# A change to a kernel

A Trainium2 kernel in raw Bass. Each change is traced through the code before it is run; then its result is given, and at the end why.

## The inputs

From the reference program:

~~~python
D_MODEL = 1024
BATCH = 1
SEQ = 512
DEPTH = 2
GRID_W = 64
CTX_LEN = 256
N_MIXERS = 3
HEAD_DIM = 64
ROPE_BASE = 10000.0
ROPE_PAIRS_PER_AXIS = HEAD_DIM // 4
Q_BLOCK = 128
NORM_EPS = 1e-6
NEG_INF = -1e30
DIFF_HEADS = D_MODEL // (2 * HEAD_DIM)
NA_HEADS = D_MODEL // HEAD_DIM
NA_KH_MAX = 8
NA_KW = 16
SWA_HEADS = D_MODEL // HEAD_DIM
SWA_KV_HEADS = SWA_HEADS // 4
SWA_WINDOW = 128
D_FF = 2816
CONV_W = 3
N_LAYERS_A = (DEPTH + N_MIXERS - 1) // N_MIXERS
N_LAYERS_B = (DEPTH + N_MIXERS - 2) // N_MIXERS
N_LAYERS_C = (DEPTH + N_MIXERS - 3) // N_MIXERS
DEPTH_2 = 1
CHUNK = 64
F_TINY = 1e-30
DN_HEADS = 4
DN_DK = 128
DN_DV = 128
DN_QK = DN_HEADS * DN_DK
DN_V = DN_HEADS * DN_DV
CONV_K = 3
HG_HEADS = 4
HG_DK = 128
HG_DV = 128
HG_K = HG_HEADS * HG_DK
HG_V = HG_HEADS * HG_DV
N_GROUPS = 4
EXPERTS_PER_GROUP = 8
N_EXPERTS = N_GROUPS * EXPERTS_PER_GROUP
TOP_K_IN_GROUP = 2
D_EXPERT = D_MODEL // 2
MOE_BLOCK = 128
N_IN = sum(IN_SIZES)
F32 = jnp.float32
def setup_inputs(seed=0):
    out = dict(first_inputs(seed))
    for name, value in second_inputs(seed + 1).items():
        if name != "x":
            out[name + "_2"] = value
    return out
def setup_inputs(seed=0):
    import zlib
    import numpy as np
    out = dict(_drawn_inputs(seed))
    spreads = {}
    factors = {'ffn_conv_b': 2.927,
     'ctx_2': 6.583,
     'c_ctx_2': 8.0,
     'b_ada_2': 2.958,
     'g_mix_2': 7.435,
     'g_ffn_2': 4.584,
     'g_final_2': 7.38,
     'dn_norm_g_2': 8.0,
     'hg_norm_g_2': 8.0,
     'b_router_grp_2': 37.717,
     'b_router_exp_2': 43.872}
    for name, (base, spread) in spreads.items():
        noise = np.random.default_rng([zlib.crc32(name.encode()), seed]).standard_normal(out[name].shape)
        drawn = base * np.exp(spread * noise) if base else spread * noise
        out[name] = jnp.asarray(drawn.astype(out[name].dtype))
    for name, factor in factors.items():
        out[name] = (out[name] * factor).astype(out[name].dtype)
    return out
~~~

## The kernel

This version passes the check below. Parts that the changes do not touch are left out, as marked.

~~~python
from contextlib import ExitStack, contextmanager
import concourse.bass as bass
import numpy as np
from concourse import mybir
from concourse.alu_op_type import AluOpType as ALU
ACT = mybir.ActivationFunctionType
F32 = mybir.dt.float32
FR = mybir.dt.float32r
U32 = mybir.dt.uint32
I32 = mybir.dt.int32
AX_X = mybir.AxisListType.X
P = 128
D = 1024
KD = D // P
TX, TC = 512, 256
TT = TX + TC
NTX, NTC = TX // P, TC // P
NT = NTX + NTC
GRID_W = 64
# ... lines 20 to 23 left out
EPS = 1e-6
NEG = -1e30
LAM_INIT = 0.8 - 0.6 * float(np.exp(-0.3 * 0))
# ... lines 27 to 29 left out
HEADS = 4
DNQKV = 3 * HEADS * P
C_Z_DN = DNQKV
C_BA = C_Z_DN + HEADS * P
C_HQ = C_BA + 16
C_HF = C_HQ + HEADS * P
C_HI = C_HF + 2 * HEADS * P
C_Z_HG = C_HI + HEADS * P
# ... lines 38 to 42 left out
DE = D // 2
KE = DE // P
TOPK = 2
# ... lines 46 to 63 left out
ROWS = {}
# ... lines 65 to 82 left out
        at, k = CONST[name]
# ... lines 84 to 103 left out
    row = (t // GRID_W).astype(np.float32)[:, None] * inv[None]
    col = (t % GRID_W).astype(np.float32)[:, None] * inv[None]
# ... lines 106 to 120 left out
class Core:
    def __init__(self, nc):
        self.nc, self.n, self.fresh, self.spent, self.place = nc, 0, [], [], {}
    def sem(self, name):
        self.n += 1
        self.fresh.append(self.nc.alloc_semaphore(f"{name}_{self.n}"))
        return self.fresh[-1]
    def sb(self, ctx, name, shape, dt=F32):
        self.n += 1
        t = ctx.enter_context(self.nc.sbuf_tensor(f"{name}_{self.n}", shape, dt))
        self.place[t.name] = self.nc.sbuf_base - 4 * int(np.prod(shape[1:]))
        return t
    def lo(self, t):
        self.n += 1
        return self.nc.alloc_sbuf_tensor_at(f"lo_{self.n}", list(t.shape), FR, offset=self.place[t.name])
    def ps(self, ctx, name, shape, dt=F32):
        self.n += 1
        return ctx.enter_context(self.nc.psum_tensor(f"{name}_{self.n}", shape, dt))
    def const(self, name):
        at, k = CONST[name]
        return self.consts[:, at:at + k]
    def vec(self, name, i=0, k=None):
        at, n = VECS[name]
        return self.vecs[:, at + i:at + i + (n if k is None else k)]
    def row(self, name):
        at, k = ROWS[name]
        return self.rows[:, at:at + k]
    @contextmanager
    def block(self):
        mine, self.fresh = self.fresh, []
        for spent in self.spent:
            self.nc.gpsimd.sem_clear(spent)
        with self.nc.Block() as block:
            yield block
        for spent in self.spent:
            self.nc.release_semaphore(spent)
        self.spent = mine
def at(i, k=1):
    return bass.ds(i, k)
def products(nc, out, left, right, start, stop):
    nc.tensor.matmul(out, left[0], right[0], start=start, stop=False)
    nc.tensor.matmul(out, left[0], right[1], start=False, stop=False)
# ... lines 163 to 188 stand in the diff
        wt = [K.sb(ctx, f"ada_w{u}", [P, KD, G]) for u in range(U)]
        wh = [K.sb(ctx, f"ada_w_hi{u}", [P, KD, G], FR) for u in range(U)]
        wl = [K.lo(t) for t in wt]
        cond = K.sb(ctx, "ada_cond", [P, KD, 2])
        both = K.sb(ctx, "ada_both", [P, KD, 4], FR)
        row = K.sb(ctx, "ada_row", [4, 6 * D])
        acc = K.ps(ctx, "ada_acc", [P, U, G])
        turned = K.ps(ctx, "ada_turned", [P, 6 * KD, 4])
        w_full, w_hi, w_split, acc_full, acc_free = (
            [K.sem("ada_" + n) for _ in range(U)] for n in ("w_full", "w_hi", "w_split", "acc_full", "acc_free"))
        laid, columns, also_loaded = K.sem("ada_laid"), K.sem("ada_columns"), K.sem("ada_also")
        block = ctx.enter_context(K.block())
        @block.sync
        def _(sp):
            with sp.Fori(0, n_groups // U) as it:
                for u in range(U):
                    sp.wait_ge(acc_full[u], it + 1)
                    sp.dma_start(wt[u][:], wv[:, :, at((it * U + u) * G, G)]).then_inc(w_full[u], 16)
        @block.tensor
        def _(pe):
            for u in range(U):
                pe.sem_inc(acc_full[u], 1)
            pe.wait_ge(laid, 1)
            with pe.Fori(0, n_groups // U) as it:
                for u in range(U):
                    pe.wait_ge(w_split[u], it + 1)
                    pe.wait_ge(acc_free[u], it + 1)
                    for c in range(KD):
                        nc.tensor.matmul(acc[0:4, u, :], both[:, c, :], wh[u][:, c, :], start=(c == 0), stop=False)
                        last = nc.tensor.matmul(acc[0:4, u, :], both[:, c, :], wl[u][:, c, :], start=False, stop=(c == KD - 1))
# ... lines 219 to 231 stand in the diff
                act.wait_ge(w_full[u], it * 16 + 16)
                nc.scalar.copy(wh[u][:], wt[u][:]).then_inc(w_hi[u], 1)
            def round_of(it, more):
                for u in range(U):
                    if u + 1 < U:
                        hi_weights(it, u + 1)
                    elif more:
                        hi_weights(it + 1, 0)
                    act.wait_ge(acc_full[u], it + 2)
                    nc.scalar.copy(row[:, at((it * U + u) * G, G)], acc[0:4, u, :]).then_inc(acc_free[u], 1)
            hi_weights(0, 0)
# ... lines 243 to 250 stand in the diff
                                  K.cond[:].rearrange("p (b s c) -> p b s c", b=2, s=2)[:, pair])
            dve.drain()
            nc.vector.tensor_copy(both[:, :, 0:2], cond[:])
            dve.drain()
            nc.vector.tensor_tensor(both[:, :, 2:4], cond[:], both[:, :, 0:2].bitcast(F32), ALU.subtract).then_inc(laid, 1)
            with dve.Fori(0, n_groups // U) as it:
                for u in range(U):
                    dve.wait_ge(w_hi[u], it + 1)
                    lo_of(nc.vector, wl[u][:], wt[u][:], wh[u][:]).then_inc(w_split[u], 1)
            dve.wait_ge(columns, 1)
            for s in range(2):
                nc.vector.tensor_tensor(K.mod[:, s, :], turned[:].rearrange("p n s -> p s n")[:, s], K.vec(bias), ALU.add)
# ... lines 263 to 266 left out
def norm(K, src, dst, weight, scale_at, shift_at, mod=True):
    nc = K.nc
    T = TX
    parts = ((0, 0, TX),)
    ones = K.const("ones")
    with ExitStack() as ctx:
        rstd = K.sb(ctx, "rstd", [P, T])
        gain = K.sb(ctx, "gain", [P, 2, KD])
# ... lines 275 to 278 left out
        block = ctx.enter_context(K.block())
        @block.scalar
        def _(act):
            for c in range(KD):
                nc.scalar.activation(squares[:, c, 0:T], src[:, c, 0:T], ACT.Square).then_inc(sq, 1)
# ... lines 284 to 295 left out
        def _(pe):
            for c in range(KD):
                pe.wait_ge(sq, c + 1)
                for s, a, b in parts:
                    last = nc.tensor.matmul(ss[:, a:b], ones, squares[:, c, a:b], start=(c == 0), stop=(c == KD - 1))
            last.then_inc(summed, 1)
# ... lines 302 to 318 left out
class Normed:
    def __init__(self, K, ctx, weight, scale_at, shift_at, ctx_tokens, by_column=False):
        self.K, self.weight, self.scale_at, self.shift_at, self.by_column = K, weight, scale_at, shift_at, by_column
# ... lines 322 to 324 left out
        self.hi = K.sb(ctx, "normed_hi", [P, KD, self.T], FR)
        self.lo = K.lo(self.h)
        self.parts = (self.hi, self.lo)
        self.rstd = K.sb(ctx, "rstd", [P, self.T])
        self.gain = K.sb(ctx, "gain", [P, 2, KD])
        self.squared, self.summed, self.inv, self.root, self.gained, self.scaled, self.shifted, self.hi_ready, self.ready = (
            K.sem("normed_" + n) for n in ("squared", "summed", "inv", "root", "gained", "scaled", "shifted", "hi", "ready"))
# ... lines 332 to 354 left out
        for s, _, _ in self.spans:
# ... lines 356 to 367 left out
    def vector(self, dve, sums):
        nc = self.K.nc
        dve.wait_ge(self.summed, 1)
        nc.vector.tensor_scalar(self.rstd[:], sums[:, 0:self.T], 1.0 / D, EPS, ALU.mult, ALU.add)
# ... lines 372 to 376 left out
        for c in range(KD):
            if c + 2 < KD:
                self.scale(c + 2).then_inc(self.scaled, 1)
            dve.wait_ge(self.shifted, c + 1)
# ... lines 381 to 390 stand in the diff
        wl = [K.lo(t) for t in wt]
        acc = K.ps(ctx, "feat_acc", [P, 2, 1024])
        sums = K.ps(ctx, "feat_norm", [P, 1024])
        w_full, w_hi, w_split, acc_full, acc_free = (
            [K.sem("feat_" + n) for _ in range(2)] for n in ("w_full", "w_hi", "w_split", "acc_full", "acc_free"))
# ... lines 396 to 405 stand in the diff
                for u in range(2):
                    dve.wait_ge(w_full[u], it * 16 + 16)
                    nc.vector.tensor_copy(wh[u][:], wt[u][:]).then_inc(w_hi[u], 1)
                    dve.wait_ge(w_hi[u], it + 1)
                    lo_of(nc.vector, wl[u][:], wt[u][:], wh[u][:]).then_inc(w_split[u], 1)
            if first:
                first.gains(dve)
            split(0)
            if first:
                first.vector(dve, sums)
            with dve.Fori(0, n_chunks // 2 - 1) as it:
                split(it + 1)
        @block.tensor
        def _(pe):
# ... lines 420 to 423 left out
            with pe.Fori(0, n_chunks // 2) as it:
                for u in range(2):
                    pe.wait_ge(w_split[u], it + 1)
                    pe.wait_ge(acc_free[u], it + 1)
                    for c in range(KD):
                        if first and u == 0:
                            pe.wait_ge(first.ready, c + 1)
# ... lines 431 to 435 left out
        def _(act):
            for u in range(2):
                act.sem_inc(acc_free[u], 1)
            if first:
                first.squares(act)
                first.scalar(act)
            with act.Fori(0, n_chunks // 2) as it:
                for u in range(2):
                    act.wait_ge(acc_full[u], it + 2)
                    evac(it * 2 + u, acc[:, u:u + 1, 0:tok]).then_inc(acc_free[u], 1)
def token_rows(K, h, w, col0, n_cols, tiles, dst):
    nc = K.nc
    G = 256
    wv = w.rearrange("(c p) n -> p c n", p=P)
    with ExitStack() as ctx:
        wt = [K.sb(ctx, f"tok_w{u}", [P, KD, G]) for u in range(2)]
        wh = [K.sb(ctx, f"tok_w_hi{u}", [P, KD, G], FR) for u in range(2)]
        wl = [K.lo(t) for t in wt]
        acc = K.ps(ctx, "tok_acc", [P, tiles, 512])
        w_full, w_hi, w_split = ([K.sem("tok_" + n) for _ in range(2)] for n in ("w_full", "w_hi", "w_split"))
        acc_full, acc_free = ([K.sem("tok_" + n) for _ in range(tiles)] for n in ("acc_full", "acc_free"))
        block = ctx.enter_context(K.block())
        @block.sync
        def _(sp):
            with sp.Fori(0, n_cols // G // 2) as it:
                for u in range(2):
                    sp.wait_ge(acc_full[tiles - 1], it * 2 + u + 1)
                    sp.dma_start(wt[u][:], wv[:, :, at((it * 2 + u) * G + col0, G)]).then_inc(w_full[u], 16)
        @block.vector
        def _(dve):
            with dve.Fori(0, n_cols // G // 2) as it:
                for u in range(2):
                    dve.wait_ge(w_full[u], it * 16 + 16)
                    nc.vector.tensor_copy(wh[u][:], wt[u][:]).then_inc(w_hi[u], 1)
                    dve.wait_ge(w_hi[u], it + 1)
                    lo_of(nc.vector, wl[u][:], wt[u][:], wh[u][:]).then_inc(w_split[u], 1)
# ... lines 472 to 484 left out
        def _(act):
            for t in range(tiles):
                act.sem_inc(acc_free[t], 1)
            with act.Fori(0, n_cols // G // 2) as it:
                for u in range(2):
                    for t in range(tiles):
                        act.wait_ge(acc_full[t], it * 2 + u + (1 if t < tiles - 1 else 3))
                        nc.scalar.copy(dst[:, t, at((it * 2 + u) * G, G)], acc[:, t, 0:G]).then_inc(acc_free[t], 1)
def rope(K, qk, n_chunks):
    nc = K.nc
    with ExitStack() as ctx:
        turned = [K.sb(ctx, f"turned{u}", [P, 1, TX]) for u in range(2)]
        acc = K.ps(ctx, "rope_acc", [P, 2, TX])
        acc_full = [K.sem("rope_full") for _ in range(2)]
        acc_free = [K.sem("rope_free") for _ in range(2)]
        sin = K.const("sin").unsqueeze(1)
        cos = K.const("cos").unsqueeze(1)
        block = ctx.enter_context(K.block())
        @block.tensor
        def _(pe):
            with pe.Fori(0, n_chunks // 2) as it:
                for u in range(2):
                    pe.wait_ge(acc_free[u], it + 1)
                    nc.tensor.matmul(acc[:, u, :], K.const("rot"), qk[:, at(it * 2 + u), 0:TX],
                                     start=True, stop=True).then_inc(acc_full[u], 1)
        @block.vector
        def _(dve):
            for u in range(2):
                dve.sem_inc(acc_free[u], 1)
            with dve.Fori(0, n_chunks // 2) as it:
                for u in range(2):
# ... lines 516 to 520 left out
                    nc.vector.tensor_tensor(part, part, turned[u][:], ALU.add).then_inc(acc_free[u], 1)
def residual(K, src, w, gate_at, tok):
    nc = K.nc
    wv = w.rearrange("(c p) n -> p c n", p=P)
    parts = ((0, 0, TX), (1, TX, TT)) if tok == TT else ((0, 0, tok),)
    with ExitStack() as ctx:
        hi = K.sb(ctx, "res_hi", [P, KD, tok], FR)
        lo = K.lo(src)
        wt = [K.sb(ctx, f"res_w{u}", [P, KD, P]) for u in range(2)]
        wh = [K.sb(ctx, f"res_w_hi{u}", [P, KD, P], FR) for u in range(2)]
        wl = [K.lo(t) for t in wt]
# ... lines 532 to 538 stand in the diff
            with sp.Fori(0, KD // 2) as it:
                for u in range(2):
                    sp.wait_ge(acc_full[u], it + 1)
                    sp.dma_start(wt[u][:], wv[:, :, at((it * 2 + u) * P, P)]).then_inc(w_full[u], 16)
        @block.scalar
        def _(act):
            with act.Fori(0, KD // 2) as it:
                for u in range(2):
                    act.wait_ge(w_full[u], it * 16 + 16)
# ... lines 548 to 556 stand in the diff
                    lo_of(nc.gpsimd, wl[u][:], wt[u][:], wh[u][:]).then_inc(w_split[u], 1)
        @block.tensor
        def _(pe):
            for u in range(2):
                pe.sem_inc(acc_full[u], 1)
            with pe.Fori(0, KD // 2) as it:
                for u in range(2):
                    pe.wait_ge(w_split[u], it + 1)
# ... lines 565 to 571 stand in the diff
                    last.then_inc(acc_full[u], 1)
        @block.vector
        def _(dve):
            for u in range(2):
# ... lines 576 to 584 stand in the diff
                    dve.wait_ge(acc_full[u], it + 2)
                    for s, a, b in parts:
                        last = nc.vector.scalar_tensor_tensor(
                            K.x[:, at(n), a:b], acc[:, u:u + 1, a:b], K.mod[:, s, at(n + gate_at)],
                            K.x[:, at(n), a:b], ALU.mult, ALU.add)
                    last.then_inc(acc_free[u], 1)
def ffn(K, first, w_up, w_down, counts, taps, bias, gate_at, tok):
# ... lines 592 to 594 left out
    parts = ((0, 0, TX), (1, TX, TT)) if tok == TT else ((0, 0, tok),)
# ... lines 596 to 603 left out
    with ExitStack() as ctx:
        wt = [K.sb(ctx, f"up_w{u}", [P, KD, 2, P]) for u in range(2)]
        wh = [K.sb(ctx, f"up_w_hi{u}", [P, KD, 2, P], FR) for u in range(2)]
        wl = [K.lo(t) for t in wt]
# ... lines 608 to 614 left out
        acc = K.ps(ctx, "ffn_acc", [P, 2, 2, 1024])
        sums = acc[:, 1, 1, :]
        up_full, up_hi, up_split, down_full, down_hi, down_split, acc_full, acc_free, mid, tapped, silu, out = (
# ... lines 618 to 621 left out
        block = ctx.enter_context(K.block())
# ... lines 623 to 649 left out
        def _(pool):
            for p, n0, count, v0 in pieces:
                with pool.Fori(0, count // 2) as it:
                    for u in range(2):
                        pool.wait_ge(up_hi[u], it + (n0 // 2 + 1))
                        lo_of(nc.gpsimd, wl[u][:], wt[u][:], wh[u][:]).then_inc(up_split[u], 1)
                with pool.Fori(0, DOWN) as it:
                    for u in range(2):
                        pool.wait_ge(down_hi[u], it + (p * DOWN + 1))
                        lo_of(nc.gpsimd, dl[u][:, 0:count, :], dt[u][:, 0:count, :], dh[u][:, 0:count, :]).then_inc(down_split[u], 1)
# ... lines 660 to 765 left out
def head_norm(K, src, chunks, tok, dst, a, eps, gain):
    nc = K.nc
    parts = ((0, TX), (TX, TT)) if tok == TT else ((0, tok),)
    pick, ident = K.const("pick"), K.const("ident")
    with ExitStack() as ctx:
# ... lines 771 to 773 left out
        spread = K.ps(ctx, "hn_spread", [P, 2, 1024])
        sq_full, summed, inv, root, spread_full, done = (
            K.sem("hn_" + n) for n in ("sq", "summed", "inv", "root", "spread", "done"))
        block = ctx.enter_context(K.block())
        @block.scalar
        def _(act):
            for n in range(chunks):
                if n >= 2:
                    act.wait_ge(summed, n - 1)
                nc.scalar.activation(sq[:, n % 2, :], src[:, n, 0:tok], ACT.Square).then_inc(sq_full, 1)
            act.wait_ge(inv, 1)
            nc.scalar.activation(rstd[:], rstd[:], ACT.Sqrt).then_inc(root, 1)
        @block.tensor
        def _(pe):
# ... lines 788 to 794 left out
            for n in range(chunks):
                if n >= 2:
                    pe.wait_ge(done, n - 1)
                for p, q in parts:
                    last = nc.tensor.matmul(spread[:, n % 2, p:q], ident[0:chunks, n:n + 1].broadcast_to([chunks, P]), rstd[:, p:q],
# ... lines 800 to 802 left out
        def _(dve):
            dve.wait_ge(summed, chunks)
            nc.vector.tensor_scalar(rstd[:], ss[0:chunks, 0:tok], a, eps, ALU.mult, ALU.add)
            dve.drain()
# ... lines 807 to 813 stand in the diff
    nc = K.nc
    scale = HD ** -0.5
    NQ = NT if diff else NTX
# ... lines 817 to 819 left out
    with ExitStack() as ctx:
        qs = [K.sb(ctx, f"att_q{u}", [P, 1, TQ]) for u in range(2)]
        ks = [K.sb(ctx, f"att_k{u}", [P, 1, TT]) for u in range(2)]
        vs = [K.sb(ctx, f"att_v{u}", [P, NT, P]) for u in range(2)]
        prob = K.sb(ctx, "prob", [P, 2, 2, TT])
# ... lines 825 to 832 left out
        S = K.ps(ctx, "scores", [P, 2, 3 * 512])
# ... lines 834 to 842 left out
        block = ctx.enter_context(K.block())
        @block.gpsimd
        def _(pool):
            with pool.Fori(0, 4) as it:
                for u in range(2):
                    hh = it * 2 + u
                    pool.wait_ge(pv, hh + 1)
                    nc.gpsimd.tensor_copy(qs[u][:], q[:, at(hh), :])
                    nc.gpsimd.tensor_copy(ks[u][:], k[:, at(hh), :])
                    nc.gpsimd.tensor_copy(vs[u][:], v[:, :, at(hh * P, P)])
                    pool.drain()
                    pool.sem_inc(staged[u], 1)
# ... lines 855 to 1015 left out
        def _(act):
# ... lines 1017 to 1024 left out
            def exps(g, qt):
# ... lines 1026 to 1028 left out
                for j in range(2):
                    if qt < NTX:
                        src = S[:, b, j * TX:(j + 1) * TX] if diff else sb_[:, b, j, :]
# ... lines 1032 to 1049 left out
            def pairs(it, more):
                for u in range(2):
# ... lines 1052 to 1058 left out
                    nc.scalar.copy(o[:, at(hh), 0:TQ], tp[:, 0:TQ].unsqueeze(1)).then_inc(t_out, 1)
            exps(0, 0)
            with act.Fori(0, 3) as it:
                pairs(it, True)
            pairs(3, False)
def first_block(K, io):
    nc = K.nc
# ... lines 1066 to 1089 stand in the diff
        with ExitStack() as ctx:
            h = Normed(K, ctx, f"norm_ffn{i}", 32, 24, i == 0)
            ffn(K, h, io["ffn_up"][i], io["ffn_down"][i], ((8, 8, 6), (12, 10))[i],
                f"conv{i}", f"conv_b{i}", 40, tok)
# ... lines 1094 to 1096 left out
def dn_inputs(K, first, w, dst):
    nc = K.nc
    wv = w.rearrange("(c p) n -> p c n", p=P)
    parts = ((0, TX), (TX, TT))
    tap0 = VECS["dn_conv"][0]
    n_chunks = DNQKV // P
    h = first.parts
    with ExitStack() as ctx:
        wt = [K.sb(ctx, f"dni_w{u}", [P, KD, P]) for u in range(2)]
        wh = [K.sb(ctx, f"dni_w_hi{u}", [P, KD, P], FR) for u in range(2)]
        wl = [K.lo(t) for t in wt]
        conv = K.sb(ctx, "dni_conv", [P, 2, TT])
        acc = K.ps(ctx, "dni_acc", [P, 2, 1024])
        sums = K.ps(ctx, "dni_norm", [P, 1024])
        w_full = [K.sem("dni_w_full") for _ in range(2)]
        acc_full = [K.sem("dni_acc_full") for _ in range(2)]
        mid = [K.sem("dni_mid") for _ in range(2)]
        acc_free = [K.sem("dni_acc_free") for _ in range(2)]
        out = [K.sem("dni_out") for _ in range(2)]
        w_hi, w_split = ([K.sem("dni_" + n) for _ in range(2)] for n in ("w_hi", "w_split"))
        block = ctx.enter_context(K.block())
        @block.sync
        def _(sp):
            with sp.Fori(0, n_chunks // 2) as it:
                for u in range(2):
                    sp.wait_ge(acc_full[u], it + 1)
                    sp.dma_start(wt[u][:], wv[:, :, at((it * 2 + u) * P, P)]).then_inc(w_full[u], 16)
        @block.gpsimd
        def _(pool):
            with pool.Fori(0, n_chunks // 2) as it:
                for u in range(2):
                    pool.wait_ge(w_hi[u], it + 1)
                    lo_of(nc.gpsimd, wl[u][:], wt[u][:], wh[u][:]).then_inc(w_split[u], 1)
# ... lines 1130 to 1191 left out
        wt = K.sb(ctx, "ba_w", [P, KD, 16])
        wh = K.sb(ctx, "ba_w_hi", [P, KD, 16], FR)
        wl = K.lo(wt)
        y, e, l = (K.sb(ctx, "ba_" + n, [P, NT, 8]) for n in "yel")
        rate = K.sb(ctx, "rate", [P, 8])
        acc = K.ps(ctx, "ba_acc", [P, NT, 16])
        w_full, w_split, summed, biased, exped, done = (
            K.sem("ba_" + n) for n in ("w", "split", "summed", "biased", "exped", "done"))
        block = ctx.enter_context(K.block())
        @block.sync
        def _(sp):
            sp.dma_start(wt[:], w[:, C_BA:C_BA + 16].rearrange("(c p) n -> p c n", p=P)).then_inc(w_full, 16)
        @block.tensor
        def _(pe):
            pe.wait_ge(w_split, 1)
            for t in range(NT):
                for c in range(KD):
                    last = products(nc, acc[:, t, :], [a[:, c, t * P:(t + 1) * P] for a in h], (wh[:, c, :], wl[:, c, :]),
                                    c == 0, c == KD - 1)
            last.then_inc(summed, 1)
# ... lines 1212 to 1229 left out
        def _(act):
            act.wait_ge(biased, 1)
            nc.scalar.activation(e[:], e[:], ACT.Exp)
            nc.scalar.activation(rate[:], K.row("a_log"), ACT.Exp)
            act.drain()
            nc.scalar.activation(l[:], e[:], ACT.Ln, bias=1.0)
            act.drain()
            act.sem_inc(exped, 1)
            nc.scalar.activation(beta[:], beta[:], ACT.Sigmoid).then_inc(done, 1)
            act.wait_ge(done, 1)
# ... lines 1240 to 1244 left out
def deltanet(K, qkv, beta, g, o):
# ... lines 1246 to 1253 left out
    with ExitStack() as ctx:
# ... lines 1255 to 1257 left out
        gx, bx, dt, egc, AT, T, U, Pm, Kb = (
            K.sb(ctx, "dn_" + n, [P, NS, P]) for n in ("gx", "bx", "dt", "egc", "AT", "T", "U", "Pm", "Kb"))
# ... lines 1260 to 1262 left out
        S = K.sb(ctx, "dn_S", [P, 2, 2, P])
        vn = K.sb(ctx, "dn_vn", [P, 2, 2, P])
        B = K.ps(ctx, "dn_banks", [P, 8, 512])
# ... lines 1266 to 1268 left out
        qk = B[:, 6, :].rearrange("p (c i) -> p c i", c=NTX)
# ... lines 1270 to 1275 left out
        block = ctx.enter_context(K.block())
# ... lines 1277 to 1516 left out
    both = lambda t: t[:].unsqueeze(1).broadcast_to([P, 2, HEADS * P])
# ... lines 1518 to 1523 left out
        block = ctx.enter_context(K.block())
# ... lines 1525 to 1568 left out
        def _(pool):
            pool.wait_ge(bound, 1)
            for t in range(NT):
                pool.wait_ge(sig, t + 1)
                nc.gpsimd.tensor_tensor(halves(k[:, t, :]), halves(k[:, t, :]), both(oml), ALU.mult)
            pool.drain()
def hgrn(K, q, fi, kk, o):
# ... lines 1576 to 1582 left out
    with ExitStack() as ctx:
# ... lines 1584 to 1589 left out
        S = ekd[:].rearrange("p (d t) i -> p d t i", d=2)
        E, ql = (K.sb(ctx, "hg_" + n, [P, 2, TX]) for n in ("E", "ql"))
        kl = ks[:, 0:2 * NTX, :].rearrange("p (u c) i -> p u (c i)", u=2)
        B = K.ps(ctx, "hg_banks", [P, 8, 512])
        span = lambda lo, n: B[:, lo:lo + n, :].rearrange("p b n -> p (b n)").rearrange("p (s i) -> p s i", i=P)
        staged, sums, taken, weighed, ds_ready, states, o_ready, o_out, head_done = (
            K.sem("hg_" + n) for n in ("staged", "sums", "taken", "weighed", "ds", "states", "o", "o_out", "head_done"))
        diff, e_ready, q_ready, k_ready, a_ready, seen, a_out = (
            K.sem("hg_" + n) for n in ("diff", "e", "ql", "kl", "att", "seen", "att_out"))
        block = ctx.enter_context(K.block())
# ... lines 1600 to 1738 left out
def times(K, a, b, hi, lo):
    nc = K.nc
    with ExitStack() as ctx:
        ready, hi_ready = K.sem("times_ready"), K.sem("times_hi")
# ... lines 1743 to 1762 stand in the diff
def merge(K, h, w_in, dn, w_dn, hg, w_hg, m):
    nc = K.nc
    gv = w_in[:, C_GATE:C_GATE + 2 * D].rearrange("(c p) (s n) -> p c s n", p=P, s=2)
    bv = [w.rearrange("(c p) n -> p c n", p=P) for w in (w_dn, w_hg)]
    src = (dn, hg)
    with ExitStack() as ctx:
        wg = [K.sb(ctx, f"gate_w{u}", [P, KD, 2, P]) for u in range(2)]
        wb = [K.sb(ctx, f"branch_w{u}", [P, 2, HEADS, P]) for u in range(2)]
        wgh = [K.sb(ctx, f"gate_w_hi{u}", [P, KD, 2, P], FR) for u in range(2)]
        wbh = [K.sb(ctx, f"branch_w_hi{u}", [P, 2, HEADS, P], FR) for u in range(2)]
        wgl, wbl = ([K.lo(t) for t in w] for w in (wg, wb))
        sig = K.sb(ctx, "gate_sig", [P, 2, 2, TX])
        acc = K.ps(ctx, "merge_acc", [P, 2, 4, TX])
        w_full, w_hi, w_split, acc_full, sig_full, out = (
            [K.sem("mrg_" + n) for _ in range(2)] for n in ("w_full", "w_hi", "w_split", "acc_full", "sig_full", "out"))
        block = ctx.enter_context(K.block())
        @block.sync
        def _(sp):
            with sp.Fori(0, KD // 2) as it:
                for u in range(2):
                    cols = at((it * 2 + u) * P, P)
                    sp.wait_ge(acc_full[u], it + 1)
                    for s in range(2):
                        sp.dma_start(wg[u][:, :, s, :], gv[:, :, s, cols]).then_inc(w_full[u], 16)
                        sp.dma_start(wb[u][:, s], bv[s][:, :, cols]).then_inc(w_full[u], 16)
        @block.gpsimd
        def _(pool):
            with pool.Fori(0, KD // 2) as it:
                for u in range(2):
                    pool.wait_ge(w_hi[u], it + 1)
                    lo_of(nc.gpsimd, wgl[u][:], wg[u][:], wgh[u][:])
                    lo_of(nc.gpsimd, wbl[u][:], wb[u][:], wbh[u][:])
                    pool.drain()
                    pool.sem_inc(w_split[u], 1)
# ... lines 1797 to 1832 left out
        def _(dve):
            for u in range(2):
                dve.sem_inc(out[u], 1)
            with dve.Fori(0, KD // 2) as it:
                for u in range(2):
                    dve.wait_ge(sig_full[u], it + 1)
                    nc.vector.tensor_tensor(sig[:, u], sig[:, u], acc[:, u, 2:4, :], ALU.mult)
                    dve.drain()
                    nc.vector.tensor_tensor(m[:, at(it * 2 + u), :], sig[:, u, 0:1, :], sig[:, u, 1:2, :], ALU.add).then_inc(out[u], 1)
# ... lines 1842 to 1846 left out
        rows = K.sb(ctx, "h_rows", [P, 2, D])
# ... lines 1848 to 1875 left out
        block = ctx.enter_context(K.block())
# ... lines 1877 to 2054 left out
def experts(K, w_gate, w_up, w_down, h_rows, y_rows, slots, blocks):
    nc = K.nc
    ident = K.const("ident")
    ORDER = (("gate", 0), ("up", 0), ("gate", 1), ("up", 1), ("down", 0), ("down", 1))
    HALVES = 2 * len(ORDER)
    RING = 4
# ... lines 2061 to 2064 left out
        wt = {k: K.sb(ctx, f"exp_{k[0]}{k[1]}", [P, KD * DE]) for k in ORDER}
        wl = {k: K.lo(wt[k]) for k in ORDER}
        wh = [K.sb(ctx, f"exp_hi{r}", [P, half_cols], FR) for r in range(RING)]
        idx = K.sb(ctx, "exp_idx", [P, 1], U32)
        xr = K.sb(ctx, "exp_x", [P, D])
        xh, xl = ([K.sb(ctx, f"exp_x{n}{u}", [P, KD * P], FR) for u in range(2)] for n in ("hi", "lo"))
        hid = [K.sb(ctx, f"exp_hid{u}", [P, DE]) for u in range(2)]
        hh, hl = (K.sb(ctx, f"exp_hid_{n}", [P, DE], FR) for n in ("hi", "lo"))
# ... lines 2073 to 2082 left out
        block = ctx.enter_context(K.block())
# ... lines 2084 to 2254 left out
def combine(K, gate, dest, y_rows):
    nc = K.nc
    ident = K.const("ident")
    with ExitStack() as ctx:
        rows = K.sb(ctx, "cmb_rows", [P, TOPK, NTX, D])
# ... lines 2260 to 2263 left out
        block = ctx.enter_context(K.block())
        @block.gpsimd
        def _(pool):
            for t in range(NTX):
                for k in range(TOPK):
                    nc.gpsimd.indirect_dma_start(out=rows[:, k, t, :], out_offset=None, in_=y_rows,
                                                 in_offset=bass.IndirectOffsetOnAxis(ap=dest[:, k, t:t + 1], axis=0)).then_inc(got[t], 16)
# ... lines 2271 to 2284 left out
        def _(pe):
            pe.wait_ge(summed, NTX)
            for n in range(KD):
                if n >= 2:
                    pe.wait_ge(out, n - 1)
                for t in range(NTX):
                    last = nc.tensor.transpose(tp[:, n % 2, 0, t * P:(t + 1) * P], f[:, t, n * P:(n + 1) * P], ident)
                last.then_inc(turned, 1)
# ... lines 2293 to 2302 stand in the diff
            with ExitStack() as proj:
# ... lines 2304 to 2338 stand in the diff
    h_rows = nc.dram_tensor("h_rows", (TX, D), F32, kind="Internal").ap()
    table = nc.dram_tensor("slot_table", (NBLK * MB, 1), F32, kind="Internal").ap()
    y_rows = nc.dram_tensor("y_rows", (NBLK * MB, D), F32, kind="Internal").ap()
    with ExitStack() as ctx:
# ... lines 2343 to 2346 left out
        with ExitStack() as rt:
            h = K.sb(rt, "ffn_h", [P, KD, TX])
            norm(K, K.x, h, "norm_ffn2", 32, 24)
            route(K, h, io["w_router"], h_rows, table, gate, dest, slots, blocks)
# ... lines 2351 to 2356 left out
        def _(dve):
            K.nc.vector.tensor_copy(K.x[:, 0:HEADS, 0:TX], o[:])
            dve.drain()
# ... lines 2360 to 2362 left out
        def _(dve):
            K.nc.vector.tensor_copy(K.x[:, :, 0:TX], t[:, :, 0:TX])
            dve.drain()
# ... lines 2366 to 2370 left out
        def _(sp):
            sp.dma_start(out.rearrange("(c p) t -> p c t", p=P), K.x[:, :, 0:TX]).then_inc(stored, 16)
            sp.wait_ge(stored, 16)
def program(nc, io, out, upto=None):
    with ExitStack() as whole:
        K = Core(nc)
        K.upto = upto
        K.x = K.sb(whole, "x", [P, KD, TT])
        K.consts = K.sb(whole, "consts", [P, N_CONST])
        K.vecs = K.sb(whole, "vecs", [P, N_VEC])
        K.rows = K.sb(whole, "rows", [P, N_ROW])
# ... lines 2382 to 2400 stand in the diff
    taps = lambda a: rows(a)
    vec = {
        "c": f["c"], "c_ctx": f["c_ctx"], "c2": f["c_2"], "c_ctx2": f["c_ctx_2"],
        "ada_b0": f["ada_b"][0], "ada_b1": f["ada_b"][1], "ada_b2": f["b_ada_2"],
# ... lines 2405 to 2409 left out
        "subln": f["a_subln"], "dn_norm": f["dn_norm_g_2"], "hg_norm": f["hg_norm_g_2"],
# ... lines 2411 to 2426 left out
    out["rows"] = np.tile(np.concatenate([line[n].reshape(-1) for n in ROWS])[None], (P, 1))
# ... lines 2428 to 2431 left out
def kernel(**inputs):
# ... lines 2433 to 2436 left out
    io = {k: nc.dram_tensor(f"in_{k}", a.shape, mybir.dt.from_np(a.dtype), kind="ExternalInput").ap()
# ... lines 2438 to 2442 left out
~~~

## The check

Each version is built for the chip and then run in the instruction-level simulator with its race detector on. The run must end, and the outputs must be finite and agree with the reference within bounds. A version can fail by a data race, a semaphore race, a deadlock, NaN or inf, wrong values, a read of memory that it has not written, or a refusal by the build. The simulator fills memory that was never written with NaN and refuses most reads of bytes that still belong to an earlier tile. The race detector takes semaphore waits and drains, with what follows from them, as order. Queue order serves between TensorE's matmuls and transposes, except in the row-tile case below; on another engine it does not order a compute instruction's write after an earlier compute instruction's read, whatever the distance. It also counts as data races, when nothing orders them, two engines on one PSUM bank and 32-partition quadrant, reads included; two matmuls from different row tiles of one tiling mode into one bank and quadrant; and two Pool instructions in which different Q7 cores both read or both write the same 16 partitions, the cores being counted from each operand's start partition. A wait on an engine's compute instruction covers its earlier compute instructions. Most reads of SBUF or PSUM bytes last written under another tensor's name are refused, padding included.

## Change 1, to the kernel above

~~~diff
--- before.py
+++ after.py
@@ -163,26 +163,29 @@
     return nc.tensor.matmul(out, left[1], right[0], start=False, stop=stop)
 def lo_of(engine, lo, value, hi):
     return engine.tensor_tensor(lo, value, hi.bitcast(F32), ALU.subtract)
-def load_all(K, consts, vecs, rows):
+def load_vectors(K, vecs):
     nc = K.nc
     loaded, siluc = K.sem("loaded"), K.sem("siluc")
     with K.block() as block:
         @block.sync
         def _(sp):
-            sp.dma_start(K.consts[:], consts).then_inc(loaded, 16)
             sp.dma_start(K.vecs[:], vecs).then_inc(loaded, 16)
-            sp.dma_start(K.rows[:], rows).then_inc(loaded, 16)
-            sp.wait_ge(loaded, 48)
+            sp.wait_ge(loaded, 16)
         @block.scalar
         def _(act):
-            act.wait_ge(loaded, 48)
+            act.wait_ge(loaded, 16)
             nc.scalar.activation(K.cond[:], K.vec("c", 0, 4 * KD), ACT.Silu).then_inc(siluc, 1)
             act.wait_ge(siluc, 1)
+        @block.vector
+        def _(dve):
+            dve.wait_ge(loaded, 16)
+            nc.vector.tensor_scalar(K.subln[:], K.vec("subln"), 1.0 - LAM_INIT, None, ALU.mult)
+            dve.drain()
 def ada(K, w, bias, pair, also):
     nc = K.nc
-    G = 512
+    G = 256
     n_groups = 6 * D // G
-    U = 3
+    U = 4
     wv = w.rearrange("(c p) n -> p c n", p=P)
     ident = K.const("ident")
     with ExitStack() as ctx:
@@ -219,13 +222,15 @@
                     last.then_inc(acc_full[u], 1)
             for u in range(U):
                 pe.wait_ge(acc_free[u], n_groups // U + 1)
+            if also:
+                pe.wait_ge(also_loaded, 16 * len(also))
             for n in range(6 * KD):
                 last = nc.tensor.transpose(turned[:, n, :], row[:, n * P:(n + 1) * P], ident[0:4, 0:4])
             last.then_inc(columns, 1)
         @block.scalar
         def _(act):
-            if also:
-                act.dma_start(also[0], also[1].rearrange("(c p) t -> p c t", p=P)).then_inc(also_loaded, 16)
+            for dst, src in also:
+                act.dma_start(dst, src).then_inc(also_loaded, 16)
             for u in range(U):
                 act.sem_inc(acc_free[u], 1)
             def hi_weights(it, u):
@@ -243,8 +248,6 @@
             with act.Fori(0, n_groups // U - 1) as it:
                 round_of(it, True)
             round_of(n_groups // U - 1, False)
-            if also:
-                act.wait_ge(also_loaded, 16)
         @block.vector
         def _(dve):
             nc.vector.tensor_copy(cond[:].rearrange("p c s -> p s c"),
@@ -381,10 +384,11 @@
             nc.vector.tensor_copy(self.hi[:, c, :], self.h[:, c, :]).then_inc(self.hi_ready, 1)
             dve.wait_ge(self.hi_ready, c + 1)
             lo_of(nc.vector, self.lo[:, c, :], self.h[:, c, :], self.hi[:, c, :]).then_inc(self.ready, 1)
-def features(K, h, w, col0, n_chunks, tok, evac, first=None):
+def features(K, h, w, segments, tok, evac, first=None):
     nc = K.nc
     wv = w.rearrange("(c p) n -> p c n", p=P)
     parts = ((0, TX), (TX, TT)) if tok == TT else ((0, tok),)
+    n_chunks = sum(n for _, n in segments)
     with ExitStack() as ctx:
         wt = [K.sb(ctx, f"feat_w{u}", [P, KD, P]) for u in range(2)]
         wh = [K.sb(ctx, f"feat_w_hi{u}", [P, KD, P], FR) for u in range(2)]
@@ -396,10 +400,13 @@
         block = ctx.enter_context(K.block())
         @block.sync
         def _(sp):
-            with sp.Fori(0, n_chunks // 2) as it:
-                for u in range(2):
-                    sp.wait_ge(acc_full[u], it + 1)
-                    sp.dma_start(wt[u][:], wv[:, :, at((it * 2 + u) * P + col0, P)]).then_inc(w_full[u], 16)
+            visits = 0
+            for col0, n in segments:
+                with sp.Fori(0, n // 2) as it:
+                    for u in range(2):
+                        sp.wait_ge(acc_full[u], it + (visits + 1))
+                        sp.dma_start(wt[u][:], wv[:, :, at((it * 2 + u) * P + col0, P)]).then_inc(w_full[u], 16)
+                visits += n // 2
         @block.vector
         def _(dve):
             def split(it):
@@ -532,7 +539,7 @@
         acc = K.ps(ctx, "res_acc", [P, 2, 1024])
         w_full, w_hi, w_split, acc_full, acc_free = (
             [K.sem("res_" + n) for _ in range(2)] for n in ("w_full", "w_hi", "w_split", "acc_full", "acc_free"))
-        hi_ready, even, odd = (K.sem("res_src_" + n) for n in ("hi", "even", "odd"))
+        hi_ready, src_split = (K.sem("res_src_" + n) for n in ("hi", "split"))
         block = ctx.enter_context(K.block())
         @block.sync
         def _(sp):
@@ -548,9 +555,6 @@
                     nc.scalar.copy(wh[u][:], wt[u][:]).then_inc(w_hi[u], 1)
         @block.gpsimd
         def _(pool):
-            for c in range(1, KD, 2):
-                pool.wait_ge(hi_ready, c + 1)
-                lo_of(nc.gpsimd, lo[:, c, 0:tok], src[:, c, 0:tok], hi[:, c, :]).then_inc(odd, 1)
             with pool.Fori(0, KD // 2) as it:
                 for u in range(2):
                     pool.wait_ge(w_hi[u], it + 1)
@@ -565,7 +569,7 @@
                     pe.wait_ge(acc_free[u], it + 1)
                     for c in range(KD):
                         if u == 0:
-                            pe.wait_ge(odd if c % 2 else even, c // 2 + 1)
+                            pe.wait_ge(src_split, c + 1)
                         for _, a, b in parts:
                             last = products(nc, acc[:, u, a:b], (wh[u][:, c, :], wl[u][:, c, :]),
                                             (hi[:, c, a:b], lo[:, c, a:b]), c == 0, c == KD - 1)
@@ -576,9 +580,8 @@
                 dve.sem_inc(acc_free[u], 1)
             for c in range(KD):
                 nc.vector.tensor_copy(hi[:, c, :], src[:, c, 0:tok]).then_inc(hi_ready, 1)
-                if c % 2 == 0:
-                    dve.wait_ge(hi_ready, c + 1)
-                    lo_of(nc.vector, lo[:, c, 0:tok], src[:, c, 0:tok], hi[:, c, :]).then_inc(even, 1)
+                dve.wait_ge(hi_ready, c + 1)
+                lo_of(nc.vector, lo[:, c, 0:tok], src[:, c, 0:tok], hi[:, c, :]).then_inc(src_split, 1)
             with dve.Fori(0, KD // 2) as it:
                 for u in range(2):
                     n = it * 2 + u
@@ -807,7 +810,7 @@
             nc.vector.reciprocal(rstd[:], rstd[:]).then_inc(inv, 1)
             for n in range(chunks):
                 dve.wait_ge(spread_full, n + 1)
-                nc.vector.scalar_tensor_tensor(dst[:, n, 0:tok], src[:, n, 0:tok], gain, spread[:, n % 2, 0:tok],
+                nc.vector.scalar_tensor_tensor(dst[:, n, 0:tok], src[:, n, 0:tok], gain[n], spread[:, n % 2, 0:tok],
                                                ALU.mult, ALU.mult).then_inc(done, 1)
             dve.drain()
 def attention(K, q, k, v, o, diff, bias_rows):
@@ -1066,24 +1069,30 @@
     for i in range(2):
         kind = "a" if i == 0 else "b"
         tok = TT if i == 0 else TX
-        ada(K, io["ada_w"][i], f"ada_b{i}", 0, (K.x[:], io["xT"]) if i == 0 else None)
+        start = ((K.x[:], io["xT"].rearrange("(c p) t -> p c t", p=P)), (K.consts[:], io["consts"]), (K.rows[:], io["rows"]))
+        ada(K, io["ada_w"][i], f"ada_b{i}", 0, start if i == 0 else ())
         with ExitStack() as ctx:
-            q = K.sb(ctx, "q", [P, KD, tok])
-            k = K.sb(ctx, "k", [P, KD, TT])
+            if i == 0:
+                qk = K.sb(ctx, "qk", [P, 2 * KD, TT])
+                q, k = qk[:, 0:KD, :], qk[:, KD:2 * KD, :]
+            else:
+                q, k = K.sb(ctx, "q", [P, KD, tok]), K.sb(ctx, "k", [P, KD, TT])
             v = K.sb(ctx, "v", [P, NT, D])
             w = io[kind + "_wqkv"][0]
             with ExitStack() as proj:
                 h = Normed(K, proj, f"norm_mix{i}", 8, 0, True)
-                features(K, h.parts, w, 0, KD, tok, lambda n, sums: nc.scalar.copy(q[:, at(n), :], sums), first=h)
-                features(K, h.parts, w, D, KD, TT, lambda n, sums: nc.scalar.copy(k[:, at(n), :], sums))
+                if i == 0:
+                    features(K, h.parts, w, ((0, 2 * KD),), TT, lambda n, sums: nc.scalar.copy(qk[:, at(n), :], sums), first=h)
+                else:
+                    features(K, h.parts, w, ((0, KD),), tok, lambda n, sums: nc.scalar.copy(q[:, at(n), :], sums), first=h)
+                    features(K, h.parts, w, ((D, KD),), TT, lambda n, sums: nc.scalar.copy(k[:, at(n), :], sums))
                 token_rows(K, h.parts, w, 2 * D, D, NT, v)
-            o = K.sb(ctx, "o", [P, KD, TT])
+            o = K.sb(ctx, "o", [P, KD, tok])
             if i == 0:
-                rope(K, q, KD)
-                rope(K, k, KD)
+                rope(K, qk, 2 * KD)
             attention(K, q, k, v, o, i == 0, io["bias_rows"])
             if i == 0:
-                head_norm(K, o, KD, tok, o, 1.0 / P, EPS, K.subln[:])
+                head_norm(K, o, KD, tok, o, 1.0 / P, EPS, [K.subln[:]] * KD)
             residual(K, o, io[kind + "_wo"][0], 16, tok)
         if K.upto == f"mix{i}":
             return
@@ -1743,20 +1752,20 @@
         block = ctx.enter_context(K.block())
         @block.vector
         def _(dve):
-            for c in range(HEADS):
+            for c in range(2 * HEADS):
                 nc.vector.tensor_tensor(a[:, c, :], a[:, c, :], b[:, c, :], ALU.mult).then_inc(ready, 1)
-            for c in range(0, HEADS, 2):
+            for c in range(0, 2 * HEADS, 2):
                 dve.wait_ge(hi_ready, c + 1)
                 lo_of(nc.vector, lo[:, c, :], a[:, c, :], hi[:, c, :])
             dve.drain()
         @block.scalar
         def _(act):
-            for c in range(HEADS):
+            for c in range(2 * HEADS):
                 act.wait_ge(ready, c + 1)
                 nc.scalar.copy(hi[:, c, :], a[:, c, :]).then_inc(hi_ready, 1)
         @block.gpsimd
         def _(pool):
-            for c in range(1, HEADS, 2):
+            for c in range(1, 2 * HEADS, 2):
                 pool.wait_ge(hi_ready, c + 1)
                 lo_of(nc.gpsimd, lo[:, c, :], a[:, c, :], hi[:, c, :])
             pool.drain()
@@ -2293,10 +2302,11 @@
 def second_block(K, io):
     nc = K.nc
     w_in = io["w_in_2"][0]
-    ada(K, io["w_ada_2"][0], "ada_b2", 1, (K.x[:, :, TX:TT], io["ctx2T"]))
+    ada(K, io["w_ada_2"][0], "ada_b2", 1, [(K.x[:, :, TX:TT], io["ctx2T"].rearrange("(c p) t -> p c t", p=P))])
     normed = lambda ctx, *how: Normed(K, ctx, "norm_mix2", 8, 0, *how)
     with ExitStack() as ctx:
-        odn = K.sb(ctx, "odn", [P, HEADS, TX])
+        o = K.sb(ctx, "branches", [P, 2 * HEADS, TX])
+        odn, ohg = o[:, 0:HEADS, :], o[:, HEADS:2 * HEADS, :]
         with ExitStack() as dn:
             qkv = K.sb(dn, "dn_qkv", [P, 3 * HEADS, TT])
             beta, g = (K.sb(dn, n, [P, NT, 8]) for n in ("dn_beta", "dn_g"))
@@ -2304,35 +2314,30 @@
                 h = normed(proj, True)
                 dn_inputs(K, h, w_in, qkv)
                 dn_gates(K, h.parts, w_in, beta, g)
-            head_norm(K, qkv[:, 0:HEADS, :], HEADS, TX, qkv[:, 0:HEADS, :], 1.0, EPS, P ** -0.5)
-            head_norm(K, qkv[:, HEADS:2 * HEADS, :], HEADS, TT, qkv[:, HEADS:2 * HEADS, :], 1.0, EPS, 1.0)
+            head_norm(K, qkv, 2 * HEADS, TT, qkv, 1.0, EPS, [P ** -0.5] * HEADS + [1.0] * HEADS)
             deltanet(K, qkv, beta, g, odn)
-        ohg = K.sb(ctx, "ohg", [P, HEADS, TX])
         with ExitStack() as hg:
             fi = K.sb(hg, "hg_fi", [P, NT, 3 * HEADS * P])
             q = K.sb(hg, "hg_qs", [P, HEADS, TX])
             with ExitStack() as proj:
                 h = normed(proj, True, True)
-                features(K, h.parts, w_in, C_HQ, HEADS, TX,
+                features(K, h.parts, w_in, ((C_HQ, HEADS),), TX,
                          lambda n, sums: nc.scalar.activation(q[:, at(n), :], sums, ACT.Silu), first=h)
                 token_rows(K, h.parts, w_in, C_HF, 3 * HEADS * P, NT, fi)
             kk = K.sb(hg, "hg_kk", [P, NT, 2 * HEADS * P])
             hg_gates(K, fi, kk)
             hgrn(K, q, fi, kk, ohg)
         h = normed(ctx, False)
-        parts = []
-        for col, o, gain in ((C_Z_DN, odn, "dn_norm"), (C_Z_HG, ohg, "hg_norm")):
-            hi = K.sb(ctx, "branch_hi", [P, HEADS, TX], FR)
-            with ExitStack() as gating:
-                z = K.sb(gating, "z", [P, HEADS, TX])
-                features(K, h.parts, w_in, col, HEADS, TX,
-                         lambda n, sums: nc.scalar.activation(z[:, at(n), :], sums, ACT.Silu), first=None if parts else h)
-                head_norm(K, o, HEADS, TX, o, 1.0 / P, EPS, K.vec(gain))
-                lo = K.lo(o)
-                times(K, o, z, hi, lo)
-            parts.append((hi, lo))
+        hi, lo = K.sb(ctx, "branches_hi", [P, 2 * HEADS, TX], FR), K.lo(o)
+        with ExitStack() as gating:
+            z = K.sb(gating, "z", [P, 2 * HEADS, TX])
+            features(K, h.parts, w_in, ((C_Z_DN, HEADS), (C_Z_HG, HEADS)), TX,
+                     lambda n, sums: nc.scalar.activation(z[:, at(n), :], sums, ACT.Silu), first=h)
+            head_norm(K, o, 2 * HEADS, TX, o, 1.0 / P, EPS, [K.vec("dn_norm")] * HEADS + [K.vec("hg_norm")] * HEADS)
+            times(K, o, z, hi, lo)
+        dn, hg = ([t[:, b * HEADS:(b + 1) * HEADS, :] for t in (hi, lo)] for b in range(2))
         m = K.sb(ctx, "merged", [P, KD, TX])
-        merge(K, h.parts, w_in, parts[0], io["w_br_dn_2"][0], parts[1], io["w_br_hg_2"][0], m)
+        merge(K, h.parts, w_in, dn, io["w_br_dn_2"][0], hg, io["w_br_hg_2"][0], m)
         residual(K, m, io["w_out_2"][0], 16, TX)
     if K.upto == "smix":
         return
@@ -2382,19 +2387,11 @@
         K.cond = K.sb(whole, "cond", [P, 4 * KD])
         K.mod = K.sb(whole, "mod", [P, 2, 48])
         K.subln = K.sb(whole, "subln", [P, 1])
-        load_all(K, io["consts"], io["vecs"], io["rows"])
-        scaled_subln(K)
+        load_vectors(K, io["vecs"])
         first_block(K, io)
         if upto is None or upto[0] == 's':
             second_block(K, io)
         store(K, out)
-def scaled_subln(K):
-    nc = K.nc
-    with K.block() as block:
-        @block.vector
-        def _(dve):
-            nc.vector.tensor_scalar(K.subln[:], K.vec("subln"), 1.0 - LAM_INIT, None, ALU.mult)
-            dve.drain()
 def layout(inputs):
     f = {k: np.asarray(v) for k, v in inputs.items()}
     rows = lambda a: np.ascontiguousarray(a).reshape(-1, P)
~~~

### Trace

1. Hunks in order.
   - `load_all` becomes `load_vectors`: only `K.vecs` is loaded (`loaded` to 16), and DVE computes `K.subln` there.
   - `ada`: `G` 512 to 256, `U` 3 to 4. This reaches `wt`, `wh`, `wl`, PSUM `acc` [P, U, G] and five semaphore families.
   - `ada`: `also` becomes a sequence of DMAs, and the wait on `also_loaded` moves from ACT to PE.
   - `features`: `segments` replaces `col0, n_chunks`.
   - `residual`: the Pool half of the source split moves to DVE; `src_split` replaces `even`, `odd`.
   - `head_norm`: `gain[n]`.
   - `first_block`: joint `qk`, one rope, `o` of width `tok`.
   - `times`: 8 chunks. `second_block`: joint `branches`, joint key/query norm, joint z.
   - `program`: `scaled_subln` removed.

2. `load_vectors`. ACT and DVE both `wait_ge(loaded, 16)` after one DMA of 16, so the full count means landed data. ACT reads `vecs` into `cond`; DVE reads `vecs` into `subln`. Two SBUF reads and separate destinations leave nothing to order. `dve.drain()` ends the DVE part.

3. Who now writes `K.consts` and `K.rows`? The three-entry `start` tuple, in the first `ada`. PE's first use of `ident` is the transpose, after `pe.wait_ge(also_loaded, 16 * len(also))`, that is 48. Three DMAs share the semaphore, but 48 is the sum of all increments, so no partial count can satisfy it. In `second_block` the list has one entry and the wait is 16; for i = 1 it is `()` and no wait is emitted. DVE's bias is `K.vec(bias)`, loaded in step 2. `columns` follows PE's wait, so K.x is also covered. Closed.

4. `ada` counts: `n_groups` = 6144 // 256 = 24, and 24 // 4 = 6 trips. Column `(it * U + u) * G` ends at 23 * 256 + 256 = 6144, inside `row`. Weight buffers were 3 * 16 KiB twice and become 4 * 8 KiB twice, a decrease. ACT's loop runs five trips plus `round_of(5, False)`, and the last `acc_free[u]` is 7 = `n_groups // U + 1`. No hang from counts.

5. `ada` PSUM. `acc = K.ps(ctx, "ada_acc", [P, U, G])` was [P, 3, 512] fp32: 2048 bytes per u, one bank each. It is now [P, 4, 256]: 1024 bytes per u. From a bank boundary, u = 0 takes bytes 0–1023 and u = 1 bytes 1024–2047 of one bank; u = 2 and u = 3 share the next. Four 1 KiB slices cannot occupy four banks contiguously from any start. Every access is on partitions 0:4, quadrant 0. Question: does anything keep PE's writes for u = 1 away from ACT's read of u = 0?

6. Trip 0 by hand. ACT increments each `acc_free[u]` to 1 and runs `hi_weights(0, 0)`. DVE splits, `w_split[0]` = 1. PE passes `acc_free[0] >= 1`, issues 16 matmuls into `acc[0:4, 0, :]`, and the last takes `acc_full[0]` from 1 to 2.
   ACT in `round_of(0, True)` at u = 0 first runs `hi_weights(0, 1)`, then `act.wait_ge(acc_full[0], 2)`, then `nc.scalar.copy(row[...], acc[0:4, 0, :])`, which raises `acc_free[0]`.
   PE for u = 1 waits `w_split[1] >= 1` and `acc_free[1] >= 1`. The first follows from `hi_weights(0, 1)`, issued before the copy of u = 0. The second was met by the initial `sem_inc`. Neither follows from the copy, so PE's writes to slice 1 and ACT's read of slice 0 are unordered in one bank and quadrant.

7. Could the ACT instruction order close it? A wait on an ACT instruction covers earlier ACT instructions only; the copy of u = 0 comes after the `w_hi[1]` producer. At u = 2 and u = 3 the shape repeats: `hi_weights(it, 3)` precedes the copy of u = 2, while `acc_free[3]` stands at `it + 1` from the previous trip. In trip 3, PE at u = 1 needs `w_split[1] >= 4` and `acc_free[1] >= 4`, the latter from trip 2's copy of slice 1, again older than trip 3's copy of slice 0. In trip 5 the same holds. The pair u = 1, u = 2 is in different banks from an aligned start, and PE at u = 0 of the next trip waits on `hi_weights(it + 1, 0)`, issued after the copy of u = 2. The Trainium skill's PSUM page says two engines on the same bank and quadrant collide whichever addresses they touch, and that the hardware does not stall. The check counts exactly that pair.

8. Values within the shared bank: `start=(c == 0)` for slice 1 clears the bank's bits, but slice 0's group has already issued its last matmul in program order, so the sums are not harmed. The fault is the concurrency alone.

9. `features`: with segments ((C_Z_DN, 4), (C_Z_HG, 4)), SP waits `acc_full[u]` at 1, 2 and then 3, 4, with `visits` = 2; DVE, PE and ACT run 4 trips over `n_chunks` = 8. Consistent.

10. `residual`: DVE issues hi then lo for c = 0..7; `src_split` reaches 8, and PE at u = 0 waits c + 1. The lo write overlays `src` after `hi_ready >= c + 1`. Sound.

11. `times`: `ready` and `hi_ready` reach 8; DVE takes even c, Pool odd, each after `hi_ready >= c + 1`. `K.lo(o)` finds `branches` in `place`, and `head_norm` has finished with it. `q`, `k`, `odn` and `ohg` are views of SBUF tensors that keep the owner's name. The constants `pick` and part of `head_norm` are left out, but 8 chunks were already used for attention. `rope` runs 16 // 2 = 8 trips over `qk`.

12. Weighing: everything outside `ada` traced closes. The bank sharing of steps 5 to 7 is met in the first `ada` block, in trip 0, and no wait orders the two engines on any schedule. The forecast is a data race by PSUM bank conflict, PE writing `acc[0:4, 1, :]` against ACT reading `acc[0:4, 0, :]`.

Verdict before the run: it fails with a data race (chance of passing: 4 in 100).

### Result

The version failed with a data race.

~~~text
PsumBankConflict: PSUM bank conflict (core 0): PE WRITE(ada_acc_25) and the earlier Activation READ(ada_acc_25) both use PSUM bank 0, partitions 0-31, and nothing orders them: the earlier instruction is Activation instruction #7 and engine PE is only synchronized with Activation instructions through #6.
Prior Instruction I-294 : ACT TensorCopy out=[dt.float32@ada_row_24_set:R[Activation_tmp_301][[6144, 4], [1, 256]]] in=[dt.float32@ada_acc_25_set:[[1024, 4], [1, 256]]]  update:S[ada_acc_free_43]++1
Current Instruction I-162 :  PE Matmult wait:S[ada_acc_free_44]>=R[PE_tmp_140] out=[dt.float32@ada_acc_25_set+256:[[1024, 4], [1, 256]]] in=[dt.float32r@ada_w_hi1_15_set:[[2048, 128], [1, 256]], dt.float32r@ada_both_23_set:[[32, 128], [1, 4]]] start_tensor_calc=True stop_tensor_calc=False tile_size=(128, 32) tile_position=(0, 0) 
~~~

## Trying a fix

Steps 5 to 7 found this fault: `ada_acc` slices are 256 fp32, 1 KiB, so I-162 writing `ada_acc_25_set+256` meets I-294 reading slice 0 in PSUM bank 0, partitions 0-31. PE is ordered only through Activation #6, and the read is #7. Each slice needs its own bank.

~~~diff
--- before.py
+++ after.py
@@ -196,5 +196,5 @@
         both = K.sb(ctx, "ada_both", [P, KD, 4], FR)
         row = K.sb(ctx, "ada_row", [4, 6 * D])
-        acc = K.ps(ctx, "ada_acc", [P, U, G])
+        acc = K.ps(ctx, "ada_acc", [P, U, 512])
         turned = K.ps(ctx, "ada_turned", [P, 6 * KD, 4])
         w_full, w_hi, w_split, acc_full, acc_free = (
@@ -218,6 +218,6 @@
                     pe.wait_ge(acc_free[u], it + 1)
                     for c in range(KD):
-                        nc.tensor.matmul(acc[0:4, u, :], both[:, c, :], wh[u][:, c, :], start=(c == 0), stop=False)
-                        last = nc.tensor.matmul(acc[0:4, u, :], both[:, c, :], wl[u][:, c, :], start=False, stop=(c == KD - 1))
+                        nc.tensor.matmul(acc[0:4, u, 0:G], both[:, c, :], wh[u][:, c, :], start=(c == 0), stop=False)
+                        last = nc.tensor.matmul(acc[0:4, u, 0:G], both[:, c, :], wl[u][:, c, :], start=False, stop=(c == KD - 1))
                     last.then_inc(acc_full[u], 1)
             for u in range(U):
@@ -244,5 +244,5 @@
                         hi_weights(it + 1, 0)
                     act.wait_ge(acc_full[u], it + 2)
-                    nc.scalar.copy(row[:, at((it * U + u) * G, G)], acc[0:4, u, :]).then_inc(acc_free[u], 1)
+                    nc.scalar.copy(row[:, at((it * U + u) * G, G)], acc[0:4, u, 0:G]).then_inc(acc_free[u], 1)
             hi_weights(0, 0)
             with act.Fori(0, n_groups // U - 1) as it:
~~~

A stride of 512 fp32 is 2 KiB, so slices 0 to 3 take four banks, and `acc_free[u]` and `acc_full[u]` already order each bank's two users. `turned` needs 768 bytes, a fifth bank of eight. Semaphore counts and columns of `row` stay as they were. The first run stopped in the first `ada`, so a later fault, likely in left-out lines of the joint norms or branches, could still show. Chance of passing: 88 in 100.

The patched version passed the check.

The run confirms that one bank per slice removes the race and that nothing else in change 1 fails the check; it was not run on a chip. The patch cures the fault and adds no wait. It keeps `G = 256`, `U = 4` and PE's overlap with ACT, and gives up half of each of four PSUM banks. A PE wait for u = 1 and 3 on the preceding slice's `acc_free` was another place to mend; it would give up the overlap of PE's writes to slices 1 and 3 with ACT's copies of slices 0 and 2.

## Why change 1 failed

The semaphores of `ada` guard slices, while the rule that decides the case is per bank and quadrant. At `G = 512` each slice was exactly one 2 KiB bank, so the same waits guarded both.

A chip would be harmed if the two accesses overlap in time: the Trainium skill's PSUM page states that this raises `PSUM_COLLISION`, with no arbitration, and that colliding reads mostly return wrong data.

The trace in hindsight. The forecast before change 1 was right, and steps 5 to 7 decided it.

Step 9 rested partly on left-out lines of `features`, and step 11 on left-out lines of `head_norm`. The patched version keeps those parts, so its result settles those doubts for the simulator.

To carry over. When a change shrinks the per-slot width of a PSUM tile, recompute bytes per slot against the 2 KiB bank, and if slots now share a bank and quadrant, check that the waits between engines cover the bank rather than only the slot.
